# A change to a kernel

A Trainium2 kernel in Tile. Each change is traced through the code before it is run; then its result is given, and at the end why.

## The inputs

From the reference program:

~~~python
D_MODEL = 1024
BATCH = 1
SEQ = 2048
DEPTH = 1
D_MIX = D_MODEL
ATTN_HEAD_DIM = 64
ATTN_HEADS = (D_MIX // 2) // ATTN_HEAD_DIM
ATTN_WIDTH = ATTN_HEADS * ATTN_HEAD_DIM
DILATED_PATTERNS = ((128, 1), (512, 4), (2048, 16))
ALIBI_MAX_BIAS = 8.0
HGRN_KEY_DIM = 128
HGRN_VAL_DIM = 128
HGRN_HEADS = (D_MIX - ATTN_WIDTH) // HGRN_VAL_DIM
HGRN_WIDTH = HGRN_HEADS * HGRN_VAL_DIM
HGRN_FDIM = HGRN_HEADS * HGRN_KEY_DIM
HGRN_CHUNK = 64
IN_SPLITS = (ATTN_WIDTH, ATTN_WIDTH, ATTN_WIDTH, HGRN_FDIM, HGRN_FDIM, HGRN_FDIM, HGRN_WIDTH, HGRN_WIDTH)
D_IN = 3 * ATTN_WIDTH + 3 * HGRN_FDIM + 2 * HGRN_WIDTH
N_EXPERTS = 16
CAPACITY_FACTOR = 2
D_FF_EXPERT = D_MODEL
NORM_EPS = 1e-6
NEG_INF = -1e30
kernel_name = "hybrid_dilated_attn_hgrn2_ecmoe"
_drawn_inputs = setup_inputs
def setup_inputs(seed: int = 0) -> dict:
    key = jax.random.key(seed)
    ks = jax.random.split(key, 16)
    f32 = jnp.float32
    nrm = lambda k, shape, fan_in: jax.random.normal(k, shape, f32) * (fan_in ** -0.5)
    gain = lambda k, shape: 1.0 + 0.02 * jax.random.normal(k, shape, f32)
    return {
        "x": jax.random.normal(ks[0], (BATCH, SEQ, D_MODEL), f32),
        "norm1_w": gain(ks[1], (DEPTH, D_MODEL)),
        "w_in": nrm(ks[2], (DEPTH, D_MODEL, D_IN), D_MODEL),
        "attn_q_norm_w": gain(ks[3], (DEPTH, ATTN_HEAD_DIM)),
        "attn_k_norm_w": gain(ks[4], (DEPTH, ATTN_HEAD_DIM)),
        "hgrn_lb_fwd": 1.0 + 0.1 * jax.random.normal(ks[5], (DEPTH + 1, HGRN_FDIM), f32),
        "hgrn_lb_bwd": 1.0 + 0.1 * jax.random.normal(ks[6], (DEPTH + 1, HGRN_FDIM), f32),
        "hgrn_out_norm_w": gain(ks[7], (DEPTH, HGRN_VAL_DIM)),
        "w_out": nrm(ks[8], (DEPTH, D_MIX, D_MODEL), D_MIX),
        "norm2_w": gain(ks[9], (DEPTH, D_MODEL)),
        "w_router": nrm(ks[10], (DEPTH, D_MODEL, N_EXPERTS), D_MODEL),
        "w_expert_gate": nrm(ks[11], (DEPTH, N_EXPERTS, D_MODEL, D_FF_EXPERT), D_MODEL),
        "w_expert_up": nrm(ks[12], (DEPTH, N_EXPERTS, D_MODEL, D_FF_EXPERT), D_MODEL),
        "w_expert_down": nrm(ks[13], (DEPTH, N_EXPERTS, D_FF_EXPERT, D_MODEL), D_FF_EXPERT),
    }
def setup_inputs(seed=0):
    import zlib
    import numpy as np
    out = dict(_drawn_inputs(seed))
    spreads = {}
    factors = {'norm1_w': 3.321,
     'attn_q_norm_w': 8.0,
     'attn_k_norm_w': 8.0,
     'hgrn_lb_fwd': 8.0,
     'hgrn_lb_bwd': 8.0,
     'hgrn_out_norm_w': 4.904,
     'norm2_w': 3.984}
    for name, (base, spread) in spreads.items():
        noise = np.random.default_rng([zlib.crc32(name.encode()), seed]).standard_normal(out[name].shape)
        drawn = base * np.exp(spread * noise) if base else spread * noise
        out[name] = jnp.asarray(drawn.astype(out[name].dtype))
    for name, factor in factors.items():
        out[name] = (out[name] * factor).astype(out[name].dtype)
    return out
~~~

## The kernel

This version passes the check below. Parts that the changes do not touch are left out, as marked.

~~~python
import math
from contextlib import ExitStack, contextmanager
import concourse.bass as bass
import concourse.tile as tile
from concourse import mybir
from concourse._compat import with_exitstack
import concourse._compat as _compat
def _warn_once_fixed(msg, *args, **kwargs):
    kwargs.pop("level", None)
_compat.warn_once_per_call_stack = _warn_once_fixed
_compat.log.warn_once_per_call_stack = _warn_once_fixed
try:
    import concourse.bass as _b
    _b.log.warn_once_per_call_stack = _warn_once_fixed
except Exception:
    pass
F32 = mybir.dt.float32
F32R = mybir.dt.float32r
BF = mybir.dt.bfloat16
I32 = mybir.dt.int32
U8 = mybir.dt.uint8
AF = mybir.ActivationFunctionType
OP = mybir.AluOpType
AX = mybir.AxisListType
PSUM = bass.MemoryType.PSUM
S, D, DIN = 2048, 1024, 4096
NT = S // 128
KC = D // 128
EPS = 1e-6
def dram_ap(t, off, ap):
    return bass.AP(tensor=t.tensor, offset=t.offset + off, ap=[list(a) for a in ap])
@with_exitstack
def encoder_layer(ctx, tc, x, norm1_w, w_in, q_norm_w, k_norm_w, lb_f, lb_b, o_norm_w, w_out,
                  norm2_w, w_router, w_gate, w_up, w_down, out):
    nc = tc.nc
    pe, act, dve, pool, sp = nc.tensor, nc.scalar, nc.vector, nc.gpsimd, nc.sync
    class Lane:
        def __init__(self, base):
            self.p = base
        @contextmanager
        def __call__(self):
            saved, tc.cur_priority = tc.cur_priority, self.p
            yield
            self.p, tc.cur_priority = tc.cur_priority, saved
    first, feed, mixer, fill = Lane(0), Lane(1 << 20), Lane(2 << 20), Lane(3 << 20)
    def scratch(name, shape, dt=F32):
        return nc.dram_tensor(name, shape, dt, kind="Internal").ap()
    lo_d = scratch("lo_d", (KC, 128, S))
    qk_d = scratch("qk_d", (4, S, 256))
    v_d = scratch("v_d", (S, 512))
    pf_d = scratch("pf_d", (4, 3, 128, S))
    pt_d = scratch("pt_d", (4, S, 256))
    num_d = scratch("num_d", (3, S, 8, 66))
    mix_d = scratch("mix_d", (S, D))
    h2_d = scratch("h2_d", (S, D))
    out_r = out.rearrange("b s d -> (b s) d")
    consts = ctx.enter_context(tc.tile_pool(name="consts", bufs=1))
    psctx = ExitStack()
    ps = psctx.enter_context(tc.tile_pool(name="ps", bufs=1, space=PSUM))
    def pm():
        return ps.tile([128, 512], F32, name="pm", bufs=2)
    def pa():
        return ps.tile([128, 512], F32, name="pa", bufs=2)
    def pb():
        return ps.tile([128, 512], F32, name="pb", bufs=2)
    def pn(shape):
        return ps.tile(shape, F32, name="pn", bufs=2)
    act.preload_act_table_set("natural_log_exp_and_others")
    ji = consts.tile([128, 128], I32, name="ji")
    pool.iota(ji, pattern=[[1, 128]], base=0, channel_multiplier=-1)
    ident = consts.tile([128, 128], F32, name="ident")
    dve.tensor_scalar(ident, ji, 0.0, None, op0=OP.is_equal)
    w1c = consts.tile([128, KC], F32, name="w1c")
    pool.dma_start(w1c, norm1_w.rearrange("o (k p) -> p (o k)", p=128))
    rst = consts.tile([128, 4, 128], F32, name="rst")
# ... lines 76 to 78 left out
    afh = consts.tile([128, 2, 16, 8], F32, name="afh")
    def rsqrt(y, a, tmp):
        act.activation(y, a, AF.Ln)
        act.activation(y, y, AF.Exp, scale=-0.5)
        dve.tensor_mul(tmp, y, y)
        dve.scalar_tensor_tensor(tmp, tmp, -0.5, a, op0=OP.mult, op1=OP.mult)
        dve.scalar_tensor_tensor(y, tmp, 1.5, y, op0=OP.add, op1=OP.mult)
    rctx = ExitStack()
    htp = rctx.enter_context(tc.tile_pool(name="htp", bufs=1, side="right"))
    hth = htp.tile([128, KC, S], F32R, name="hth")
    ring = rctx.enter_context(tc.tile_pool(name="ring", bufs=1, side="right"))
    xctx = ExitStack()
    xp = xctx.enter_context(tc.tile_pool(name="xp", bufs=1))
    def phase0(g):
        xs = []
        for i in range(4):
            t = g * 4 + i
            xt = xp.tile([128, D], F32, name="xt", bufs=8)
            sp.dma_start(xt, x[0, t * 128:(t + 1) * 128, :])
            xs.append(xt)
        ss = xp.tile([128, 4], F32, name="ss", bufs=2)
        y = xp.tile([128, 4], F32, name="ssy", bufs=2)
        tm = xp.tile([128, 4], F32, name="sst", bufs=2)
        for i in range(4):
            junk = xp.tile([128, D], F32, name="junk", bufs=2)
            act.activation(junk, xs[i], AF.Square, accum_out=ss[:, i:i + 1])
        dve.tensor_scalar(ss, ss, 1.0 / D, EPS, op0=OP.mult, op1=OP.add)
        rsqrt(y, ss, tm)
        for i in range(4):
            dve.tensor_scalar(xs[i], xs[i], y[:, i:i + 1], None, op0=OP.mult)
        for k in range(KC):
            p = (pa, pb)[k % 2]()
            for i in range(4):
                pe.transpose(p[:, i * 128:(i + 1) * 128], xs[i][:, k * 128:(k + 1) * 128], ident)
            sl = slice(g * 512, (g + 1) * 512)
            act.activation(hth[:, k, sl], p, AF.Copy, scale=w1c[:, k:k + 1])
            lo = xp.tile([128, 512], F32R, name="lo", bufs=4)
            dve.scalar_tensor_tensor(lo, p, w1c[:, k:k + 1], hth[:, k, sl].bitcast(F32),
                                     op0=OP.mult, op1=OP.subtract)
            sp.dma_start(lo_d[k, :, sl], lo.bitcast(F32))
    AQ, AK, AV, HQ, HF, HB, HI, HG = [512 * i for i in range(8)]
    def prep(cols, kc):
        raw = ring.tile([128, 2, 128], F32, name="wraw", bufs=5)
        hi = ring.tile([128, 256], F32R, name="whi", bufs=11)
        lo = ring.tile([128, 256], F32R, name="wlo", bufs=11)
        sp.dma_start(raw, dram_ap(w_in, kc * 128 * DIN + cols[0], [[DIN, 128], [cols[1] - cols[0], 2], [1, 128]]))
        raw = raw.rearrange("p b c -> p (b c)")
        act.activation(hi, raw, AF.Copy)
        dve.tensor_sub(lo, raw, hi.bitcast(F32))
        return hi, lo
    def evac_qk(u):
        stage = {}
        def f(i, p):
            if i % 4 == 0:
                stage[0] = ring.tile([128, 4, 256], F32, name="ast", bufs=2)
            st = stage[0]
            act.activation(st[:, i % 4, :], p[:, :256], AF.Copy)
            if i % 4 == 3:
                g = i // 4
                ss = ring.tile([128, 4, 4], F32, name="ass", bufs=2)
                y = ring.tile([128, 4, 4], F32, name="asy", bufs=2)
                tm = ring.tile([128, 4, 4], F32, name="asm", bufs=2)
                for i2 in range(0, 4, 2):
                    sq = ring.tile([128, 2, 256], F32, name="asq", bufs=1)
                    act.activation(sq, st[:, i2:i2 + 2, :], AF.Square)
                    dve.tensor_reduce(ss[:, i2:i2 + 2], sq.rearrange("p i (j c) -> p i j c", c=64), axis=AX.X, op=OP.add)
                dve.tensor_scalar(ss, ss, 1.0 / 64, EPS, op0=OP.mult, op1=OP.add)
                rsqrt(y, ss, tm)
                sv = st.rearrange("p i (j c) -> p i j c", c=64)
                dve.tensor_mul(sv, sv, y[:, :, :, None].to_broadcast([128, 4, 4, 64]))
                sp.dma_start(qk_d[u, g * 512:(g + 1) * 512, :].rearrange("(i p) c -> p i c", p=128), st)
        return f
    def evac_to(dst):
        def f(i, p):
            t = ring.tile([128, 256], F32, name="est", bufs=3)
            act.activation(t, p[:, :256], AF.Copy)
            sp.dma_start(dst(i), t)
        return f
    def project(cols, kind, ev):
        with feed():
            pieces = [prep(cols, kc) for kc in range(KC)]
        for g in range(8):
            lot = []
            with feed():
                for k2 in range(4):
                    t = ring.tile([128, 2, 256], F32R, name="hlo", bufs=9)
                    sp.dma_start(t.bitcast(F32), lo_d.rearrange("k p s -> p k s")[:, k2 * 2:k2 * 2 + 2, g * 256:(g + 1) * 256])
                    lot.append(t)
            for b in range(2):
                bs = slice(b * 128, (b + 1) * 128)
                with fill():
                    p = pm()
                    o = p[:, :256]
                    for kc in range(KC):
# ... lines 173 to 175 left out
                        if kind == "t":
                            l, r = (hs[:, bs], ls[:, bs]), (hi, lo)
                        else:
                            l, r = (hi[:, bs], lo[:, bs]), (hs, ls)
                        pe.matmul(o, l[0], r[0], start=kc == 0, stop=False)
                        pe.matmul(o, l[0], r[1], start=False, stop=False)
                        pe.matmul(o, l[1], r[0], start=False, stop=kc == KC - 1)
                with feed():
                    if kind == "t":
                        ev(g * 2 + b, p)
                    else:
                        ev((b, g), p)
    def unit_qk(u):
        project([AQ + 128 * u, AK + 128 * u], "t", evac_qk(u))
    def unit_v(i):
        project([AV + 256 * i, AV + 256 * i + 128], "t",
                evac_to(lambda t: v_d[t * 128:(t + 1) * 128, i * 256:(i + 1) * 256]))
    def unit_vg(h):
        project([HI + 128 * h, HG + 128 * h], "t", evac_to(lambda t: pt_d[h, t * 128:(t + 1) * 128, :]))
    def unit_f(cols, hs, js):
        project(cols, "f", evac_to(lambda bg: pf_d[hs[bg[0]], js[bg[0]], :, bg[1] * 256:(bg[1] + 1) * 256]))
    def unit_qf(h):
        unit_f([HQ + 128 * h, HF + 128 * h], (h, h), (0, 1))
    def unit_b(h):
        unit_f([HB + 128 * h, HB + 128 * h + 128], (h, h + 1), (2, 2))
    LEVELS = (64, 32, 16, 8, 4, 2, 1)
    def hg_setup(p):
        T = {}
        T["E"] = p.tile([128, S + 1], F32, name="gE", bufs=1)
        T["Ek"] = p.tile([128, S], F32, name="gEk", bufs=1)
        T["Sb"] = p.tile([128, 16, 128], F32, name="gSb", bufs=1)
        T["Sf"] = [p.tile([128, 128], F32, name=f"gSf{i}", bufs=1) for i in range(2)]
        T["Tb"] = p.tile([128, 16], F32, name="gTb", bufs=1)
        T["eT"] = p.tile([128, 16], F32, name="geT", bufs=1)
        tmp = p.tile([128, 3, 32], I32, name="gmt", bufs=1)
        prt, col, xr = (tmp[:, i, :] for i in range(3))
        pool.iota(prt, pattern=[[0, 32]], base=0, channel_multiplier=1)
        pool.iota(col, pattern=[[1, 32]], base=0, channel_multiplier=0)
# ... lines 214 to 216 left out
        for m in (8, 4, 2, 1, 0):
            mk = p.tile([128, 32], U8, name=f"mk_{m}", bufs=1)
# ... lines 219 to 222 left out
        raw = p.tile([128, 2, 2, 4], F32, name="lbraw", bufs=1)
# ... lines 224 to 226 left out
        mx = p.tile([128, 2, 4], F32, name="lbmx", bufs=1)
# ... lines 228 to 231 left out
        lb = T["lb"] = p.tile([128, 2, 4], F32, name="lb", bufs=1)
        om = T["om"] = p.tile([128, 2, 4], F32, name="om", bufs=1)
# ... lines 234 to 237 left out
        T["lom"] = p.tile([128, 2, 4], F32, name="lom", bufs=1)
        dve.tensor_scalar(T["lom"], om, 1e-19, None, op0=OP.max)
        act.activation(T["lom"], T["lom"], AF.Ln)
        T["ow"] = p.tile([128, 128], F32, name="ow", bufs=1)
        pool.dma_start(T["ow"], dram_ap(o_norm_w, 0, [[0, 128], [1, 128]]))
        return T
    def ch(t):
        return t.rearrange("p (c i) -> p c i", c=4)
    def hg_head(p, T, h):
        E, Ek, Sb, Sf, Tb, eT = (T[k] for k in ("E", "Ek", "Sb", "Sf", "Tb", "eT"))
        def load_v(g):
            vt = p.tile([128, 4, 128], F32, name="vt", bufs=2)
            sp.dma_start(vt, dram_ap(pt_d, (h * S + g * 512) * 256, [[256, 128], [128 * 256, 4], [1, 128]]))
            return vt
        def gates(g, d):
            z = p.tile([128, 512], F32, name="gz", bufs=3)
            sp.dma_start(z, pf_d[h, 1 + d, :, g * 512:(g + 1) * 512])
            l1 = p.tile([128, 512], F32, name="gz", bufs=3)
            dve.tensor_scalar(z, z, 40.0, -40.0, op0=OP.min, op1=OP.max)
            act.activation(l1, z, AF.Exp)
            act.activation(l1, l1, AF.Ln, bias=1.0)
            dve.tensor_sub(z, z, l1)
            act.activation(z, z, AF.Exp)
            act.activation(z, z, AF.Ln, bias=T["lb"][:, d, h:h + 1], scale=T["om"][:, d, h:h + 1])
            return z, l1
        def trans(kd):
            pt = pb()
            for c in range(4):
                pe.transpose(pt[:, c * 128:(c + 1) * 128], kd[:, c * 128:(c + 1) * 128], ident)
            kt = p.tile([128, 512], F32, name="gkt", bufs=1)
            act.activation(kt, pt, AF.Copy)
            return kt
        def umm(pu, kt, vt):
            for c in range(4):
                pe.matmul(pu[:, c * 128:(c + 1) * 128], kt[:, c * 128:(c + 1) * 128], vt[:, c, :],
                          start=True, stop=True)
            return pu
        dve.memset(Sb[:, 15, :], 0.0)
        dve.memset(E[:, 0:S + 1:128], 0.0)
        for g in (3, 2, 1, 0):
# ... lines 278 to 287 left out
            kd = p.tile([128, 512], F32, name="gkd", bufs=2)
            act.activation(kd, Ek[:, a:a + 512], AF.Exp)
            pu = umm(pb(), trans(kd), vt)
            for c in (3, 2, 1, 0):
                cc = g * 4 + c
                if cc:
                    dve.scalar_tensor_tensor(Sb[:, cc - 1, :], Sb[:, cc, :], eT[:, cc:cc + 1],
                                             pu[:, c * 128:(c + 1) * 128], op0=OP.mult, op1=OP.add)
        dve.memset(Sf[0], 0.0)
        for g in range(4):
# ... lines 298 to 301 left out
            q = p.tile([128, 512], F32, name="gq", bufs=1)
            sp.dma_start(q, pf_d[h, 0, :, sl])
            gt = p.tile([128, 4, 128], F32, name="gg", bufs=1)
            sp.dma_start(gt, dram_ap(pt_d, (h * S + a) * 256 + 128, [[256, 128], [128 * 256, 4], [1, 128]]))
            z, l1 = gates(g, 0)
            P = p.tile([128, 512], F32, name="gP", bufs=2)
            Pk = p.tile([128, 512], F32, name="gPk", bufs=1)
            ef = p.tile([128, 4], F32, name="gef", bufs=2)
            dve.tensor_tensor_scan(P, rst, z, 0.0, OP.mult, OP.add)
            act.activation(ef, P[:, 127::128], AF.Exp)
            dve.scalar_tensor_tensor(Pk, l1, T["lom"][:, 0, h:h + 1], P, op0=OP.subtract, op1=OP.add)
            def silu(t):
                s = p.tile([128, 512], F32, name="gts", bufs=2)
                dve.tensor_scalar(s, t, -40.0, None, op0=OP.max)
                act.activation(s, s, AF.Exp, scale=-1.0)
                act.activation(s, s, AF.Ln, bias=1.0)
                act.activation(s, s, AF.Exp, scale=-1.0)
                dve.tensor_mul(t, t, s)
            silu(q)
            kd = p.tile([128, 512], F32, name="gkd", bufs=2)
            tf = ch(P)[:, :, 127:128].to_broadcast([128, 4, 128])
            dve.tensor_tensor(ch(kd), tf, ch(Pk), op=OP.subtract)
            act.activation(kd, kd, AF.Exp)
            pu = umm(pn([128, 512]), trans(kd), vt)
            A = p.tile([128, 4, 128], F32, name="gA", bufs=1)
            C = p.tile([128, 4, 32], F32, name="gC", bufs=1)
            def level(m):
                d = p.tile([128, 2, 512], F32, name="gd", bufs=3)
                if m == 0:
                    act.activation(d[:, 0], l1, AF.Exp, scale=-1.0, bias=T["lom"][:, 0, h:h + 1])
                    dve.tensor_sub(d[:, 1], Ekg, Eg)
                    act.activation(d[:, 1], d[:, 1], AF.Exp)
                    dve.tensor_add(d[:, 0], d[:, 0], d[:, 1])
                    return d[:, 0], q
                def v(t):
                    return t.rearrange("p (g i) -> p g i", i=2 * m)
                n = 256 // m
                d1, d2 = v(d[:, 0]), v(d[:, 1])
                rP = v(P)[:, :, m - 1:m].to_broadcast([128, n, m])
                rE = v(Eg)[:, :, m:m + 1].to_broadcast([128, n, m])
                dve.tensor_tensor(d1[:, :, :m], rP, v(Pk)[:, :, :m], op=OP.subtract)
                dve.tensor_tensor(d1[:, :, m:], v(Ekg)[:, :, m:], rE, op=OP.subtract)
                dve.tensor_tensor(d2[:, :, :m], rE, v(Eg)[:, :, :m], op=OP.subtract)
                dve.tensor_tensor(d2[:, :, m:], v(P)[:, :, m:], rP, op=OP.subtract)
                act.activation(d, d, AF.Exp)
                dve.tensor_mul(d[:, 1], d[:, 1], q)
                return d[:, 0], d[:, 1]
            pA = pa()
            for m in (64, 32):
                k_, q_ = level(m)
                for c in range(4):
                    if m == 64:
                        s = slice(c * 128, (c + 1) * 128)
                        pe.matmul(pA[:, s], k_[:, s], q_[:, s], start=True, stop=True)
                    else:
                        for j in range(4):
                            s = slice(c * 128 + 32 * j, c * 128 + 32 * j + 32)
                            t = slice(c * 128 + 32 * (j ^ 1), c * 128 + 32 * (j ^ 1) + 32)
                            pe.matmul(pA[32 * j:32 * j + 32, t], k_[:, s], q_[:, t], start=True, stop=True)
            act.activation(A, ch(pA), AF.Copy)
            for ms in ((16, 8, 4), (2, 1, 0)):
                pC = pa()[:, :384].rearrange("p (l c t) -> p l c t", l=3, c=4)
                for i, m in enumerate(ms):
                    k_, q_ = level(m)
                    for c in range(4):
                        for j in range(4):
                            s = slice(c * 128 + 32 * j, c * 128 + 32 * j + 32)
                            pe.matmul(pC[32 * j:32 * j + 32, i, c, :], k_[:, s], q_[:, s], start=True, stop=True)
                for i, m in enumerate(ms):
                    if m == 16:
                        act.activation(C, pC[:, i], AF.Copy)
                    else:
                        dve.copy_predicated(C, T["mask"][m][:, None, :].to_broadcast([128, 4, 32]), pC[:, i])
            for j in range(4):
                s = slice(32 * j, 32 * j + 32)
                act.activation(A[s, :, s], C[s], AF.Copy)
            silu(gt.rearrange("p c v -> p (c v)"))
            dve.tensor_mul(gt, gt, T["ow"][:, None, :].to_broadcast([128, 4, 128]))
            qa = p.tile([128, 512], F32, name="gqa", bufs=1)
            qb = p.tile([128, 512], F32, name="gqb", bufs=1)
            act.activation(qa, P, AF.Exp)
            dve.tensor_mul(qa, qa, q)
            tb = Tb[:, g * 4:g * 4 + 4, None].to_broadcast([128, 4, 128])
            dve.tensor_tensor(ch(qb), tb, ch(Eg), op=OP.subtract)
            act.activation(qb, qb, AF.Exp)
            dve.tensor_mul(qb, qb, q)
            po = pb()
            for c in range(4):
                cc = g * 4 + c
                s = slice(c * 128, (c + 1) * 128)
                last = cc == 15
                pe.matmul(po[:, s], A[:, c, :], vt[:, c, :], start=True, stop=False)
                if not last:
                    pe.matmul(po[:, s], qb[:, s], Sb[:, cc, :], start=False, stop=cc == 0)
                if cc:
                    pe.matmul(po[:, s], qa[:, s], Sf[cc % 2], start=False, stop=True)
                if not last:
                    dve.scalar_tensor_tensor(Sf[(cc + 1) % 2], Sf[cc % 2], ef[:, c:c + 1], pu[:, s],
                                             op0=OP.mult, op1=OP.add)
            sq = p.tile([128, 512], F32, name="gsq", bufs=1)
            act.activation(sq, po, AF.Square)
            ss = p.tile([128, 4], F32, name="gss", bufs=2)
            y = p.tile([128, 4], F32, name="gsy", bufs=2)
            tm = p.tile([128, 4], F32, name="gsm", bufs=2)
            dve.tensor_reduce(ss, ch(sq), axis=AX.X, op=OP.add)
            dve.tensor_scalar(ss, ss, 1.0 / 128, EPS, op0=OP.mult, op1=OP.add)
            rsqrt(y, ss, tm)
            o = p.tile([128, 4, 128], F32, name="go", bufs=1)
            for c in range(4):
                dve.scalar_tensor_tensor(o[:, c], po[:, c * 128:(c + 1) * 128], y[:, c:c + 1], gt[:, c],
                                         op0=OP.mult, op1=OP.mult)
            sp.dma_start(dram_ap(mix_d, a * D + 512 + h * 128, [[D, 128], [128 * D, 4], [1, 128]]), o)
    def att_setup(p):
        T = {}
        dl = p.tile([128, 256], F32, name="dl", bufs=1)
        T["ad"], T["mk"] = [], []
        for v, (base, w) in enumerate(((-64, 256), (0, 128))):
            a = p.tile([128, w], F32, name=f"ad{v}", bufs=1)
            pool.iota(dl[:, :w], pattern=[[1, w]], base=base, channel_multiplier=-1,
                      allow_small_or_imprecise_dtypes=True)
            dve.tensor_scalar(a, dl[:, :w], -1.0, None, op0=OP.mult)
            dve.tensor_tensor(a, a, dl[:, :w], op=OP.max)
            m = p.tile([128, w], F32, name=f"mk{v}", bufs=1)
# ... lines 425 to 427 left out
        wq = p.tile([128, 1], F32, name="wq", bufs=1)
        wk = p.tile([128, 1], F32, name="wk", bufs=1)
        for s in range(2):
            pool.dma_start(wq[s * 64:(s + 1) * 64, :], q_norm_w.rearrange("o d -> d o"))
            pool.dma_start(wk[s * 64:(s + 1) * 64, :], k_norm_w.rearrange("o d -> d o"))
        dve.tensor_scalar(wq, wq, -0.125, None, op0=OP.mult)
        T["wq"], T["wk"] = wq, wk
        return T
    def att_head(p, T, h):
        u, s2 = h // 2, h % 2
        slope = 2.0 ** -(h + 1)
        qs = p.tile([128, S], F32R, name="qs", bufs=1)
        kh = p.tile([128, S], F32R, name="kh", bufs=1)
        kl = p.tile([128, S], F32R, name="kl", bufs=1)
        for g in range(4):
            x4 = p.tile([128, 2, 4, 2, 64], F32, name="x4", bufs=2)
            for j in range(2):
                for dup in range(2):
                    sp.dma_start(x4[:, j, :, dup, :],
                                 dram_ap(qk_d, (u * S + g * 512) * 256 + 128 * j + 64 * s2,
                                         [[256, 128], [128 * 256, 4], [1, 64]]))
            sl = slice(g * 512, (g + 1) * 512)
            for j in range(2):
                pt = pb()
                for i in range(4):
                    pe.transpose(pt[:, i * 128:(i + 1) * 128],
                                 x4[:, j, i].rearrange("p d c -> p (d c)"), ident)
                if j == 0:
                    act.activation(qs[:, sl], pt, AF.Copy, scale=T["wq"])
                    dve.scalar_tensor_tensor(qs[64:, sl], pt[64:], T["wq"][64:], qs[64:, sl].bitcast(F32),
                                             op0=OP.mult, op1=OP.subtract)
                else:
                    act.activation(kh[:, sl], pt, AF.Copy, scale=T["wk"])
                    dve.scalar_tensor_tensor(kl[:, sl], pt, T["wk"], kh[:, sl].bitcast(F32),
                                             op0=OP.mult, op1=OP.subtract)
        def block(pat, n0, units, w, tab, vp, nst, pnum):
            pS = pa()
            ex = p.tile([128, 512], F32, name="ex", bufs=4)
            pT = pb()
            eT = p.tile([128, 512], F32, name="eT", bufs=2)
            for j, (q0, dil, k0, lo, hi, blk) in enumerate(units):
                qa = qs[:, q0:q0 + dil * 127 + 1:dil]
                c = slice(j * w + lo, j * w + hi)
                e = k0 + dil * (hi - lo - 1) + 1
                pe.matmul(pS[:, c], qa, kh[:, k0:e:dil], start=True, stop=False)
                pe.matmul(pS[:, c], qa, kl[:, k0:e:dil], start=False, stop=True)
                m = nst[:, n0 % 4 + j, 65:66]
                dve.tensor_tensor_reduce(ex[:, c], pS[:, c], tab[:, lo:hi], 1.0, 3e38, OP.add, OP.min, m)
                act.activation(ex[:, c], ex[:, c], AF.Exp, bias=m, scale=-1.0)
            pieces = []
            for j, un in enumerate(units):
                for lo, nk, b in un[5]:
                    c = j * w + lo // 128 * 128
                    pe.transpose(pT[:nk, c:c + 128], ex[:, j * w + lo:j * w + lo + nk], ident)
                    if pieces and pieces[-1][0] == nk:
                        pieces[-1][2] = c + 128
                    else:
                        pieces.append([nk, c, c + 128])
            for nk, c0, c1 in pieces:
                if len(pieces) == 1 and n0 % 8 < 6:
                    dve.tensor_copy(eT[:nk, c0:c1], pT[:nk, c0:c1])
                else:
                    act.activation(eT[:nk, c0:c1], pT[:nk, c0:c1], AF.Copy)
            for j, un in enumerate(units):
                nb = len(un[5])
                for i, (lo, nk, b) in enumerate(un[5]):
                    c = j * w + lo // 128 * 128
                    pe.matmul(pnum[:, n0 % 4 + j, :], eT[:nk, c:c + 128], vp[:nk, b, :],
                              start=i == 0, stop=i == nb - 1)
        for pat, dil in enumerate((1, 4, 16)):
            L = S // dil
            tw, v = ((256, 0), (256, 0), (128, 1))[pat]
            tab = p.tile([128, 256], F32, name="tab", bufs=2)
            dve.scalar_tensor_tensor(tab[:, :tw], T["ad"][v], slope * dil, T["mk"][v], op0=OP.mult, op1=OP.add)
            voff = 64 * h
            vp = p.tile([128, 20 if pat == 1 else 17, 65], F32, name="vp", bufs=2)
            dve.memset(vp[:, :, 64:65], 1.0)
            units = []
            if pat == 2:
                sp.dma_start(vp[:, :16, :64], dram_ap(v_d, voff, [[16 * 512, 128], [512, 16], [1, 64]]))
                for r in range(16):
                    units.append((r, dil, r, 0, 128, [(0, 128, r)]))
            else:
                nb, ld = L // 128, dil * 512
                for r in range(dil):
                    o, b0 = voff + r * 512, r * (nb + 1)
                    sp.dma_start(vp[:64, b0, :64], dram_ap(v_d, o, [[ld, 64], [1, 64]]))
                    sp.dma_start(vp[:, b0 + 1:b0 + nb, :64],
                                 dram_ap(v_d, o + 64 * ld, [[ld, 128], [128 * ld, nb - 1], [1, 64]]))
                    sp.dma_start(vp[:64, b0 + nb, :64], dram_ap(v_d, o + (L - 64) * ld, [[ld, 64], [1, 64]]))
                    for i in range(nb):
                        lo, hi = (64 if i == 0 else 0), (192 if i == nb - 1 else 256)
                        blk = [(lo, 128 - lo, b0 + i), (128, hi - 128, b0 + i + 1)]
                        units.append((r + dil * 128 * i, dil, r + dil * (128 * i - 64 + lo), lo, hi, blk))
            per = 2 if pat < 2 else 4
            for n4 in range(0, 16, 4):
                nst = p.tile([128, 4, 66], F32, name="nst", bufs=4)
                pnum = pn([128, 512])[:, :260].rearrange("p (j c) -> p j c", j=4)
                for n in range(n4, n4 + 4, per):
                    block(pat, n, units[n:n + per], 512 // per, tab, vp, nst, pnum)
                act.activation(nst[:, :, :65], pnum, AF.Copy)
                first_row, rows = ((n4 * 128, (1, 128)), (n4 // 4, (4, 512)), (n4, (16, 1)))[pat]
                sp.dma_start(dram_ap(num_d, (pat * S + first_row) * 528 + h * 66,
                                     [[rows[0] * 528, 128], [rows[1] * 528, 4], [1, 66]]), nst)
        for g in range(4):
            cb = p.tile([128, 4, 3, 66], F32, name="cb", bufs=2)
            for pt in range(3):
                sp.dma_start(cb[:, :, pt, :], dram_ap(num_d, (pt * S + g * 512) * 528 + h * 66,
                                                      [[528, 128], [128 * 528, 4], [1, 66]]))
            w = p.tile([128, 4, 3], F32, name="cw", bufs=2)
            dn = p.tile([128, 4, 3], F32, name="cd", bufs=2)
            m8 = p.tile([128, 4], F32, name="cm", bufs=2)
            d8 = p.tile([128, 4], F32, name="cdd", bufs=2)
            mv = cb[:, :, :, 65]
            dve.tensor_reduce(m8, mv, axis=AX.X, op=OP.min)
            dve.tensor_tensor(w, m8[:, :, None].to_broadcast([128, 4, 3]), mv, op=OP.subtract)
            act.activation(w, w, AF.Exp)
            dve.tensor_mul(dn, w, cb[:, :, :, 64])
            dve.tensor_reduce(d8, dn, axis=AX.X, op=OP.add)
            dve.reciprocal(d8, d8)
            dve.tensor_mul(w, w, d8[:, :, None].to_broadcast([128, 4, 3]))
            nv = cb[:, :, :, :64]
            dve.tensor_mul(nv, nv, w[:, :, :, None].to_broadcast([128, 4, 3, 64]))
            ao = p.tile([128, 4, 64], F32, name="ao", bufs=2)
            dve.tensor_add(ao, cb[:, :, 0, :64], cb[:, :, 1, :64])
            dve.tensor_add(ao, ao, cb[:, :, 2, :64])
            sp.dma_start(dram_ap(mix_d, g * 512 * D + h * 64, [[D, 128], [128 * D, 4], [1, 64]]), ao)
    def op_setup(op):
        T = {"op": op}
        T["wh"] = op.tile([128, KC, D], F32R, name="woh", bufs=1)
        T["wl"] = op.tile([128, KC, D], F32R, name="wol", bufs=1)
        T["wr"] = op.tile([128, KC, 16], F32, name="wr", bufs=1)
        sp.dma_start(T["wr"], w_router[0].rearrange("(k p) e -> p k e", p=128))
        T["w2"] = op.tile([128, D], F32, name="w2", bufs=1)
        sp.dma_start(T["w2"], dram_ap(norm2_w, 0, [[0, 128], [1, D]]))
        for k in (4, 5, 6, 7, 0, 1, 2, 3):
            raw = op.tile([128, D], F32, name="oxt", bufs=3)
            sp.dma_start(raw, w_out[0, k * 128:(k + 1) * 128, :])
            act.activation(T["wh"][:, k, :], raw, AF.Copy)
            dve.tensor_sub(T["wl"][:, k, :], raw, T["wh"][:, k, :].bitcast(F32))
        return T
    def op_mm(T, c, half, src, bank):
        op = T["op"]
        r = slice(c * 128, (c + 1) * 128)
        with feed():
            mt = op.tile([128, 512], F32, name="mx", bufs=2)
            sp.dma_start(mt, mix_d[r, half * 512:(half + 1) * 512])
            xt = op.tile([128, D], F32, name="oxt", bufs=3)
            sp.dma_start(xt, src[r, :])
            mh = op.tile([128, 4, 128], F32R, name="mh", bufs=2)
            ml = op.tile([128, 4, 128], F32R, name="ml", bufs=2)
        with fill():
            pt = bank()
            for k in range(4):
                pe.transpose(pt[:, k * 128:(k + 1) * 128], mt[:, k * 128:(k + 1) * 128], ident)
        with feed():
            ptv = pt.rearrange("p (k t) -> p k t", k=4)
            act.activation(mh, ptv, AF.Copy)
            dve.tensor_sub(ml, ptv, mh.bitcast(F32))
# ... lines 587 to 597 left out
        with feed():
            sp.dma_start(out_r[r, :], xt)
        return xt
    def op_tile(T, c):
        op = T["op"]
        r = slice(c * 128, (c + 1) * 128)
        xt = op_mm(T, c, 0, out_r, pa)
        ss = op.tile([128, 1], F32, name="oss", bufs=2)
        y = op.tile([128, 1], F32, name="osy", bufs=2)
        tm = op.tile([128, 1], F32, name="osm", bufs=2)
        h2 = op.tile([128, D], F32, name="h2", bufs=2)
        act.activation(h2, xt, AF.Square, accum_out=ss)
        dve.tensor_scalar(ss, ss, 1.0 / D, EPS, op0=OP.mult, op1=OP.add)
        rsqrt(y, ss, tm)
        dve.scalar_tensor_tensor(h2, xt, y, T["w2"], op0=OP.mult, op1=OP.mult)
        sp.dma_start(h2_d[r, :], h2)
        ht = op.tile([128, KC, 128], F32, name="ht", bufs=2)
        for q in range(2):
            pt = pb()
            for k in range(4):
                pe.transpose(pt[:, k * 128:(k + 1) * 128], h2[:, (q * 4 + k) * 128:(q * 4 + k + 1) * 128], ident)
            act.activation(ht[:, q * 4:q * 4 + 4, :], pt.rearrange("p (k t) -> p k t", k=4), AF.Copy)
        pl = pn([128, 512])
        for k in range(KC):
            pe.matmul(pl[:, :16], ht[:, k, :], T["wr"][:, k, :], start=k == 0, stop=k == KC - 1)
        mx = op.tile([128, 1], F32, name="omx", bufs=2)
        lg = op.tile([128, 16], F32, name="olg", bufs=2)
        sm = op.tile([128, 1], F32, name="osum", bufs=2)
        dve.tensor_reduce(mx, pl[:, :16], axis=AX.X, op=OP.max, negate=True)
        act.activation(lg, pl[:, :16], AF.Exp, bias=mx, accum_out=sm)
        dve.reciprocal(sm, sm)
        dve.tensor_scalar(afh[:, c % 2, :, c // 2], lg, sm, None, op0=OP.mult)
    with first():
        for g in range(4):
# ... lines 632 to 634 left out
    def heads(u):
        with mixer():
            for h in (2 * u, 2 * u + 1):
                att_head(ap_, AT, h)
# ... lines 639 to 641 left out
    with mixer():
        gp = gctx.enter_context(tc.tile_pool(name="hgp", bufs=1))
        G = hg_setup(gp)
# ... lines 645 to 661 left out
    with mixer():
        ap_ = actx.enter_context(tc.tile_pool(name="attp", bufs=1))
        AT = att_setup(ap_)
# ... lines 665 to 673 left out
    op = octx.enter_context(tc.tile_pool(name="op", bufs=1, side="right"))
    with feed():
        OT = op_setup(op)
# ... lines 677 to 686 left out
    rt = ctx.enter_context(tc.tile_pool(name="rt", bufs=1))
    wp = ctx.enter_context(tc.tile_pool(name="wp", bufs=1))
    CAP = 256
    blk = rt.tile([128, 128], F32, name="blk", bufs=1)
    tri = rt.tile([128, 128], F32, name="tri", bufs=1)
    e1 = rt.tile([128, 128], I32, name="e1", bufs=1)
    e2 = rt.tile([128, 128], I32, name="e2", bufs=1)
    pool.iota(e1, pattern=[[0, 128]], base=0, channel_multiplier=1)
    pool.iota(e2, pattern=[[1, 128]], base=0, channel_multiplier=0)
    dve.tensor_scalar(e1, e1, 3, None, op0=OP.logical_shift_right)
    dve.tensor_scalar(e2, e2, 3, None, op0=OP.logical_shift_right)
    dve.tensor_tensor(blk, e1, e2, op=OP.is_equal)
    dve.tensor_scalar(tri, ji, 0.0, None, op0=OP.is_gt)
    dve.tensor_mul(tri, tri, blk)
    NB = 15
    kk = rt.tile([128, NB, 3], I32, name="kk", bufs=1)
# ... lines 703 to 705 left out
    ones2 = rt.tile([128, 256], F32, name="ones2", bufs=1)
    dve.memset(ones2, 1.0)
    iot = rt.tile([128, CAP], F32, name="iot", bufs=1)
    pool.iota(iot, pattern=[[1, CAP]], base=0, channel_multiplier=0, allow_small_or_imprecise_dtypes=True)
    iotb = rt.tile([128, CAP], BF, name="iotb", bufs=1)
    dve.tensor_copy(iotb, iot)
    vals = rt.tile([128, 2, 128, 5], BF, name="vals", bufs=1)
    tid = rt.tile([128, 2, 16, 8], F32, name="tid", bufs=1)
    for hf in range(2):
# ... lines 715 to 717 left out
    pid = rt.tile([128, 256], F32, name="pid", bufs=1)
    pool.iota(pid, pattern=[[0, 256]], base=0, channel_multiplier=1, allow_small_or_imprecise_dtypes=True)
    dve.tensor_copy(vals[:, :, :, 1], pid.rearrange("p (f e) -> p f e", f=2))
    V = rt.tile([128, 256], F32, name="V", bufs=1)
    pV = pb()
    for hf in range(2):
        pe.transpose(pV[:, hf * 128:(hf + 1) * 128], afh[:, hf].rearrange("p e s -> p (e s)"), ident)
    dve.tensor_copy(V, pV[:, :256])
    cand = rt.tile([128, 3], I32, name="cand", bufs=2)
    cur = rt.tile([128, 1], I32, name="cur", bufs=2)
    dve.memset(cur, 0)
    dve.tensor_copy(cand, kk[:, 0, :])
    junk = rt.tile([128, 256], BF, name="rjunk", bufs=1)
    for i in range(NB):
        cnt = rt.tile([128, 3], F32, name="cnt", bufs=2)
# ... lines 733 to 737 left out
        pk = rt.tile([128, 1], F32, name="pk", bufs=2)
        g3 = rt.tile([128, 3], F32, name="g3", bufs=2)
        dve.tensor_scalar(g3, pc[:, :3], CAP - 0.5, 0.0, op0=OP.is_gt, op1=OP.add, accum_out=pk)
        pki = rt.tile([128, 1], I32, name="pki", bufs=2)
        dve.tensor_scalar(pki, pk, float(1 << (28 - 2 * i)), None, op0=OP.mult)
        nc2 = rt.tile([128, 1], I32, name="cur", bufs=2)
        dve.tensor_tensor(nc2, cur, pki, op=OP.bitwise_or)
        cur = nc2
        if i + 1 < NB:
            cand = rt.tile([128, 3], I32, name="cand", bufs=2)
            dve.tensor_tensor(cand, kk[:, i + 1, :], cur.to_broadcast([128, 3]), op=OP.bitwise_or)
    tau = cur.bitcast(F32)
    gt = rt.tile([128, 256], F32, name="gt", bufs=1)
    eq = rt.tile([128, 256], F32, name="eq", bufs=1)
    n2 = rt.tile([128, 2], F32, name="n2", bufs=1)
# ... lines 753 to 757 left out
    re = rt.tile([128, 256], F32, name="re", bufs=1)
    dve.tensor_tensor_scan(re, ones2, eq, 0.0, OP.mult, OP.add)
    need = rt.tile([128, 1], F32, name="need", bufs=1)
# ... lines 761 to 765 left out
    pos = rt.tile([128, 256], F32, name="pos", bufs=1)
# ... lines 767 to 769 left out
    off = rt.tile([128, 1], F32, name="off", bufs=1)
# ... lines 771 to 774 left out
    for hf in range(2):
        pe.transpose(pT[:, hf * 128:(hf + 1) * 128], pos[:, hf * 128:(hf + 1) * 128], ident)
    post = rt.tile([128, 256], F32, name="post", bufs=1)
    dve.tensor_copy(post, pT[:, :256])
    av = afh.rearrange("p f e s -> p f (e s)")
    r1 = rt.tile([128, 2, 128], F32, name="r1", bufs=1)
# ... lines 781 to 787 left out
    mp = ctx.enter_context(tc.tile_pool(name="mp", bufs=1, side="right"))
    mps = ctx.enter_context(tc.tile_pool(name="mps", bufs=1, space=PSUM))
    def pt2():
        return mps.tile([128, 512], F32, name="mpt", bufs=2)
    def lists(e):
        pl = pt2()
        n = 0
        for hf in range(2):
            for sg in range(8):
                col = e * 8 + sg
                oh = mp.tile([128, CAP], BF, name="oh", bufs=3)
# ... lines 799 to 803 left out
        lv = mp.tile([128, 2, 8], F32, name="lv", bufs=2)
        plv = pl[:, :16].rearrange("p (s c) -> p s c", s=2)
        dve.tensor_copy(lv[:, :, :5], plv[:, :, :5])
        ix = mp.tile([128, 2], I32, name="ix", bufs=3)
        gt_ = mp.tile([128, 2], F32, name="gate", bufs=3)
# ... lines 809 to 812 left out
    def gather(ix):
        xg = []
        for s in range(2):
            t = mp.tile([128, D], F32, name="xg", bufs=3)
            pool.indirect_dma_start(out=t, out_offset=None, in_=h2_d,
                                    in_offset=bass.IndirectOffsetOnAxis(ap=ix[:, s:s + 1], axis=0))
            xg.append(t)
        return xg
    def xt_of(xg):
        xh = mp.tile([128, KC, 256], F32R, name="xh", bufs=2)
        xl = mp.tile([128, KC, 256], F32R, name="xl", bufs=2)
        for kq in range(4):
            p = pt2()
            for j in range(4):
                k, s = kq * 2 + j // 2, j % 2
                pe.transpose(p[:, j * 128:(j + 1) * 128], xg[s][:, k * 128:(k + 1) * 128], ident)
            pv_ = p.rearrange("p (k t) -> p k t", k=2)
            act.activation(xh[:, kq * 2:kq * 2 + 2, :], pv_, AF.Copy)
            dve.tensor_sub(xl[:, kq * 2:kq * 2 + 2, :], pv_, xh[:, kq * 2:kq * 2 + 2, :].bitcast(F32))
        return xh, xl
    raws = {}
    def w_raw(e, kind, i):
        t = wp.tile([128, 2048], F32, name="mraw", bufs=3)
        if kind < 2:
            src = (w_gate, w_up)[kind]
            sp.dma_start(t.rearrange("p (k c) -> p k c", k=KC),
                         src[0, e, :, i * 256:(i + 1) * 256].rearrange("(k p) c -> p k c", p=128))
        else:
            sp.dma_start(t.rearrange("p (f c) -> p f c", f=2),
                         w_down[0, e, i * 256:(i + 1) * 256, :].rearrange("(f p) c -> p f c", p=128))
        return t
    def w_split(e, kind, b):
# ... lines 845 to 851 left out
        hi = wp.tile([128, KC, 128], F32R, name="mhi", bufs=6)
        lo = wp.tile([128, KC, 128], F32R, name="mlo", bufs=6)
# ... lines 854 to 856 left out
    def expert(e, xh, xl, ix, gate):
        hh = mp.tile([128, KC, 256], F32R, name="hh", bufs=1)
        hl = mp.tile([128, KC, 256], F32R, name="hl", bufs=1)
        for fb in range(KC):
            p = mps.tile([128, 512], F32, name="mpg", bufs=2)
# ... lines 862 to 868 left out
            sg = mp.tile([128, 256], F32, name="sg", bufs=2)
# ... lines 870 to 873 left out
        py = [mps.tile([128, 512], F32, name="mpy", bufs=4) for _ in range(4)]
# ... lines 875 to 885 left out
        for s in range(2):
            yt = mp.tile([128, D], F32, name="yt", bufs=2)
# ... lines 888 to 891 left out
    def ready(e):
        ix, gate = lists(e)
        return (*xt_of(gather(ix)), ix, gate)
# ... lines 895 to 900 left out
_INS = ["x", "norm1_w", "w_in", "attn_q_norm_w", "attn_k_norm_w", "hgrn_lb_fwd", "hgrn_lb_bwd",
        "hgrn_out_norm_w", "w_out", "norm2_w", "w_router", "w_expert_gate", "w_expert_up", "w_expert_down"]
_OUTS = [((1, S, D), "float32")]
def kernel(**inputs):
# ... lines 905 to 911 left out
    for name in _INS:
        a = _np.ascontiguousarray(inputs[name])
        arrays[f"in_{name}_dram"] = a
        args.append(nc.dram_tensor(f"in_{name}_dram", a.shape, _mybir.dt.from_np(a.dtype), kind="ExternalInput").ap())
    for i, (shape, dtype) in enumerate(_OUTS):
        dt = _mybir.dt.from_np(_np.dtype(dtype))
        args.append(nc.dram_tensor(f"out_{i}_dram", shape, dt, kind="ExternalOutput").ap())
# ... lines 919 to 923 left out
~~~

## The check

Each version is built for the chip and then run in the instruction-level simulator with its race detector on. The run must end, and the outputs must be finite and agree with the reference within bounds. A version can fail by a data race, a semaphore race, a deadlock, NaN or inf, wrong values, a read of memory that it has not written, or a refusal by the build. The simulator fills memory that was never written with NaN and refuses most reads of bytes that still belong to an earlier tile. Tile gives a tile its slot at its first write; tiles of one tag take their slots in the order in which the code first writes them, while other ready work may be reordered; a deadlock over slots is found when the kernel is built.

## Change 1, to the kernel above

~~~diff
--- before.py
+++ after.py
@@ -50,7 +50,7 @@
     v_d = scratch("v_d", (S, 512))
     pf_d = scratch("pf_d", (4, 3, 128, S))
     pt_d = scratch("pt_d", (4, S, 256))
-    num_d = scratch("num_d", (3, S, 8, 66))
+    num_d = scratch("num_d", (2, 8, S, 66))
     mix_d = scratch("mix_d", (S, D))
     h2_d = scratch("h2_d", (S, D))
     out_r = out.rearrange("b s d -> (b s) d")
@@ -440,18 +440,16 @@
         kh = p.tile([128, S], F32R, name="kh", bufs=1)
         kl = p.tile([128, S], F32R, name="kl", bufs=1)
         for g in range(4):
-            x4 = p.tile([128, 2, 4, 2, 64], F32, name="x4", bufs=2)
-            for j in range(2):
-                for dup in range(2):
-                    sp.dma_start(x4[:, j, :, dup, :],
-                                 dram_ap(qk_d, (u * S + g * 512) * 256 + 128 * j + 64 * s2,
-                                         [[256, 128], [128 * 256, 4], [1, 64]]))
             sl = slice(g * 512, (g + 1) * 512)
             for j in range(2):
-                pt = pb()
+                x4 = p.tile([128, 4, 64], F32, name="x4", bufs=4)
+                sp.dma_start(x4, dram_ap(qk_d, (u * S + g * 512) * 256 + 128 * j + 64 * s2,
+                                         [[256, 128], [128 * 256, 4], [1, 64]]))
+                pt = (pa, pb)[j]()
                 for i in range(4):
-                    pe.transpose(pt[:, i * 128:(i + 1) * 128],
-                                 x4[:, j, i].rearrange("p d c -> p (d c)"), ident)
+                    for hf in range(2):
+                        pe.matmul(pt[hf * 64:hf * 64 + 64, i * 128:(i + 1) * 128], x4[:, i, :], ident,
+                                  start=True, stop=True)
                 if j == 0:
                     act.activation(qs[:, sl], pt, AF.Copy, scale=T["wq"])
                     dve.scalar_tensor_tensor(qs[64:, sl], pt[64:], T["wq"][64:], qs[64:, sl].bitcast(F32),
@@ -494,6 +492,7 @@
                     c = j * w + lo // 128 * 128
                     pe.matmul(pnum[:, n0 % 4 + j, :], eT[:nk, c:c + 128], vp[:nk, b, :],
                               start=i == 0, stop=i == nb - 1)
+        own = p.tile([128, 16, 66], F32, name="own", bufs=2)
         for pat, dil in enumerate((1, 4, 16)):
             L = S // dil
             tw, v = ((256, 0), (256, 0), (128, 1))[pat]
@@ -521,37 +520,42 @@
                         units.append((r + dil * 128 * i, dil, r + dil * (128 * i - 64 + lo), lo, hi, blk))
             per = 2 if pat < 2 else 4
             for n4 in range(0, 16, 4):
-                nst = p.tile([128, 4, 66], F32, name="nst", bufs=4)
+                if pat < 2:
+                    nst = p.tile([128, 4, 66], F32, name="nst", bufs=4)
+                else:
+                    nst = own[:, n4:n4 + 4, :]
                 pnum = pn([128, 512])[:, :260].rearrange("p (j c) -> p j c", j=4)
                 for n in range(n4, n4 + 4, per):
                     block(pat, n, units[n:n + per], 512 // per, tab, vp, nst, pnum)
                 act.activation(nst[:, :, :65], pnum, AF.Copy)
-                first_row, rows = ((n4 * 128, (1, 128)), (n4 // 4, (4, 512)), (n4, (16, 1)))[pat]
-                sp.dma_start(dram_ap(num_d, (pat * S + first_row) * 528 + h * 66,
-                                     [[rows[0] * 528, 128], [rows[1] * 528, 4], [1, 66]]), nst)
-        for g in range(4):
-            cb = p.tile([128, 4, 3, 66], F32, name="cb", bufs=2)
-            for pt in range(3):
-                sp.dma_start(cb[:, :, pt, :], dram_ap(num_d, (pt * S + g * 512) * 528 + h * 66,
-                                                      [[528, 128], [128 * 528, 4], [1, 66]]))
-            w = p.tile([128, 4, 3], F32, name="cw", bufs=2)
-            dn = p.tile([128, 4, 3], F32, name="cd", bufs=2)
-            m8 = p.tile([128, 4], F32, name="cm", bufs=2)
-            d8 = p.tile([128, 4], F32, name="cdd", bufs=2)
-            mv = cb[:, :, :, 65]
-            dve.tensor_reduce(m8, mv, axis=AX.X, op=OP.min)
-            dve.tensor_tensor(w, m8[:, :, None].to_broadcast([128, 4, 3]), mv, op=OP.subtract)
-            act.activation(w, w, AF.Exp)
-            dve.tensor_mul(dn, w, cb[:, :, :, 64])
-            dve.tensor_reduce(d8, dn, axis=AX.X, op=OP.add)
-            dve.reciprocal(d8, d8)
-            dve.tensor_mul(w, w, d8[:, :, None].to_broadcast([128, 4, 3]))
-            nv = cb[:, :, :, :64]
-            dve.tensor_mul(nv, nv, w[:, :, :, None].to_broadcast([128, 4, 3, 64]))
-            ao = p.tile([128, 4, 64], F32, name="ao", bufs=2)
-            dve.tensor_add(ao, cb[:, :, 0, :64], cb[:, :, 1, :64])
-            dve.tensor_add(ao, ao, cb[:, :, 2, :64])
-            sp.dma_start(dram_ap(mix_d, g * 512 * D + h * 64, [[D, 128], [128 * D, 4], [1, 64]]), ao)
+                if pat < 2:
+                    first_row, rows = ((n4 * 128, (1, 128)), (n4 // 4, (4, 512)))[pat]
+                    sp.dma_start(dram_ap(num_d, ((pat * 8 + h) * S + first_row) * 66,
+                                         [[rows[0] * 66, 128], [rows[1] * 66, 4], [1, 66]]), nst)
+        cb = p.tile([128, 2, 16, 66], F32, name="cb", bufs=1)
+        for pat in range(2):
+            sp.dma_start(cb[:, pat], dram_ap(num_d, (pat * 8 + h) * S * 66, [[16 * 66, 128], [66, 16], [1, 66]]))
+        parts = [cb[:, 0], cb[:, 1], own]
+        w = p.tile([128, 3, 16], F32, name="cw", bufs=2)
+        m8 = p.tile([128, 16], F32, name="cm", bufs=2)
+        d8 = p.tile([128, 16], F32, name="cd", bufs=2)
+        dn = p.tile([128, 16], F32, name="cdd", bufs=2)
+        dve.tensor_tensor(m8, cb[:, 0, :, 65], cb[:, 1, :, 65], op=OP.min)
+        dve.tensor_tensor(m8, m8, own[:, :, 65], op=OP.min)
+        for i, t in enumerate(parts):
+            dve.tensor_sub(w[:, i], m8, t[:, :, 65])
+        act.activation(w, w, AF.Exp)
+        dve.tensor_mul(d8, w[:, 0], cb[:, 0, :, 64])
+        for i in (1, 2):
+            dve.tensor_mul(dn, w[:, i], parts[i][:, :, 64])
+            dve.tensor_add(d8, d8, dn)
+        dve.reciprocal(d8, d8)
+        dve.tensor_mul(w, w, d8[:, None, :].to_broadcast([128, 3, 16]))
+        for i, t in enumerate(parts):
+            dve.tensor_mul(t[:, :, :64], t[:, :, :64], w[:, i, :, None].to_broadcast([128, 16, 64]))
+        for t in parts[:2]:
+            dve.tensor_add(own[:, :, :64], own[:, :, :64], t[:, :, :64])
+        sp.dma_start(dram_ap(mix_d, h * 64, [[16 * D, 128], [D, 16], [1, 64]]), own[:, :, :64])
     def op_setup(op):
         T = {"op": op}
         T["wh"] = op.tile([128, KC, D], F32R, name="woh", bufs=1)
~~~

### Trace

1. The diff, hunk by hunk.
   - `num_d`: shape becomes (2, 8, S, 66).
   - q/k load: `x4` becomes [128,4,64] with bufs=4. The PSUM tile alternates between `pa` and `pb`, and eight matmuls against `ident` replace four transposes.
   - `own`: a new [128,16,66] tag with bufs=2.
   - n4 loop: for pat 2, `nst` is a view of `own`, and the DMA to `num_d` runs only for pat 0 and 1.
   - Combine: `cb` becomes [128,2,16,66] with bufs=1, `cw`/`cm`/`cd`/`cdd` are reshaped, and `ao` and the g loop are gone. One DMA goes to `mix_d`.

2. Does the new matmul produce what the transpose did? `x4[:, i, :]` is lhsT with K=128 tokens and M=64 channels, and `ident` is the moving operand with N=128. Output [c,t] = sum over p of x4[p,c]·I[p,t] = x4[t,c]. For hf=0 it lands on partitions 0-63, for hf=1 on 64-127. The old operand was `"p d c -> p (d c)"` with two copies of the channels, so both halves held the same c. Layout equal.

3. Is that matmul legal? Both operands are F32 in SBUF, the output is [64,128] fp32, and its start partition is 0 or 64, both allowed column tile positions. Columns i=3 reach 384..511, the end of one 2 KiB bank. K is the full 128 rows, so there is one row tile and the row-tile collision does not arise. Multiplying by 1 and adding zeros needs finite inputs, and `qk_d` holds normalised finite values.

4. Do the repeated `start=True` flags destroy anything? For i=1, hf=0 the flag clears the written bits of quadrants 0 and 1 over the whole bank, i=0 columns included. The Trainium skill's PSUM page says only bits are cleared, never data, and nothing here accumulates afterwards (`stop=True` on each). All 128 partitions × 512 columns are written before `act.activation(qs[:, sl], pt, ...)`. Closed.

5. Can the banks run out or lock? The pools are pm, pa, pb, pn at 2 each, 8 banks, unchanged. g=0: j=0 takes a pa slot, j=1 a pb slot. g=2, j=0 needs the pa slot of g=0, released by the ScalarE copy and the DVE subtract into `qs[64:]`, which depend on nothing later. The first `pS` in `block` takes pa after g=3. No holder waits on a later pa tile. `x4` needs 8 tiles over 4 slots; g=2, j=0 reuses that of g=0, j=0, freed by its eight matmuls.

6. Does `num_d` addressing stay inside and agree? Write: `((pat * 8 + h) * S + first_row) * 66`, rows stepping by rows[0], rows[1].
   - pat 0, n4=12: first_row 1536, plus 128·3 + 127 = 2047.
   - pat 1, n4=4: units 4..7 have r=1, i=0..3 and query rows 1+4p+512i. The code gives first_row 1, steps (4,512), last row 1+508+1536 = 2045. For n4=12, r=3, the last is 2047.
   - Each pattern covers 2048 rows once. The read `[[16 * 66, 128], [66, 16], [1, 66]]` covers rows 16p+i, up to 2047. Largest head and pattern: (15·2048+2047)·66+65 is the last element of the tensor.

7. Is the read of `num_d` ordered after the writes? All four writes per pattern come earlier in code, on the same DRAM tensor and overlapping the read range. Tile records RAW by access history and generates the DMA semaphores. Each (pat, h) plane is written and read once per head, and no other head touches it. A shared queue gives no completion order, so the tracked dependency is what closes this.

8. Does `own` have the same row mapping? pat 2 unit r has q0=r, dil=16, so partition p is query r+16p. `nst = own[:, n4:n4 + 4, :]` and index `n0 % 4 + j` with n0=n4 gives own index n4+j = r. So own[p,r] is row 16p+r, as in `cb[p, pat, r]`. The store `[[16 * D, 128], [D, 16], [1, 64]]` writes row 16p+i, columns h·64..+63; the last is row 2047. Match.

9. Is every byte of `own` written before use? Column 65: `m` of `tensor_tensor_reduce`, for n=0,4,8,12 and j=0..3, all 16. Columns 0..64: `act.activation(nst[:, :, :65], pnum, AF.Copy)`, four times four. Complete. The tile() call precedes the pat loop, but the slot is given at the first write in pat 2. Head h+2 reuses the slot after head h's `mix_d` store; `cb` of head h+1 waits for head h's multiplies and adds. Both waits point backwards.

10. Does the combine compute the same? m8 = minimum of the three column-65 values, w = m8 - m_i, then Exp with an argument ≤ 0. d8 = Σ w·den with all three parts (`w[:, 0]`, then i=1,2). Its reciprocal scales w, the numerators are scaled, then `own` gains cb0 and cb1. `dn` is rewritten for i=2 after its add, and Tile orders the same-engine RAW and WAR. The in-place multiply leaves columns 64 and 65 alone, and they were read earlier. `w[:, i, :, None]` has shape [128,16,1] before the broadcast to 64. At least one w is 1, so the denominator is positive.

11. Name clashes? The second `for pat in range(2)` and the local `w` come after all `block` calls, which take `pat` and `w` as parameters. `parts` and `t` do not feed any closure.

12. Is there room? Per partition in `attp`: x4 8192 to 4096, cb 6336 to 8448, own +8448, ao -2048, small tiles 256 to 768. Net +4928 bytes. Totals while ring lives:
   - consts about 4128, hth 65536, ring 59776: 129440.
   - attp: setup 4104, qs/kh/kl 24576, ex 8192, eT 4096, tab 2048, vp 10400, nst 4224, x4 4096, own 8448, cb 8448, small 768: 79400.
   - Sum 208840 against about 208 KiB, leaving about 4,000 bytes before slight padding.
   
   With `op` (about 111 KB) in place of hth and ring the sum is smaller. The hgp pool, about 75 KB, could not share that space with the old attp either. The omitted consts and `att_setup` lines are not counted, and the pool closings are among lines left out. It fits on the printed lines, with a thin margin.

13. Do the mix_d stores disturb the later reads? `op_mm` reads `mix_d[r, half * 512:...]`, and row block c now depends on all eight heads' single stores instead of one g store each. All precede it in code for half 0 as far as printed; the calling lines are left out. A wider strided footprint can only add backward dependencies. The DMA has 2048 runs of 256 B on 128 partitions, far below 65,535 per engine.

14. Weighing. No fault found. The riskiest new access is the use of `own` beside `cb` under one row mapping, closed by `units.append((r, dil, r, 0, 128, [(0, 128, r)]))` against the 16-row stride of the `cb` load and of the store. The residual risk is the SBUF total of step 12. The forecast is that the version passes.

Verdict before the run: it passes the check (chance of passing: 87 in 100).

### Result

The version passed the check.

## Why change 1 passed

A near version was refused by the build:

~~~text
AssertionError: matmul: the stationary operand (lhsT) lowers to [[256, 128], [0, 2], [1, 64]], which must be a [K, M] pattern with exactly one free dimension (got 3 dims including the partition dim); slice or rearrange lhsT so its free dims merge (the compiler back end: "RHS AP can only have one free dimension")
  line 922, in kernel: encoder_layer(tc, *args)
  line 667, in encoder_layer: heads(0)
  line 640, in heads: att_head(ap_, AT, h)
  line 450, in att_head: pe.transpose(pt[:, i * 128:(i + 1) * 128], x4[:, i, None, :].to_broadcast([128, 2, 64]), ident)
~~~

From that version to this one:

~~~diff
--- before.py
+++ after.py
@@ -448,5 +448,7 @@
                 pt = (pa, pb)[j]()
                 for i in range(4):
-                    pe.transpose(pt[:, i * 128:(i + 1) * 128], x4[:, i, None, :].to_broadcast([128, 2, 64]), ident)
+                    for hf in range(2):
+                        pe.matmul(pt[hf * 64:hf * 64 + 64, i * 128:(i + 1) * 128], x4[:, i, :], ident,
+                                  start=True, stop=True)
                 if j == 0:
                     act.activation(qs[:, sl], pt, AF.Copy, scale=T["wq"])
~~~

The place most easily broken is the q/k load. `x4` no longer holds the channels twice, yet `qs`, `kh` and `kl` still need them on partitions 0-63 and 64-127.

The near version made the second copy by broadcasting the operand, `x4[:, i, None, :].to_broadcast([128, 2, 64])`. The build refused it: lhsT lowers to `[[256, 128], [0, 2], [1, 64]]`, two free dimensions, and the message requires exactly one. That rule decides the case and comes from the message; a stride of 0 does not merge with `[1, 64]`.

Here `x4[:, i, :]` is one run of 64, and the duplication moves to the output, `pt[hf * 64:hf * 64 + 64, i * 128:(i + 1) * 128]`. Each half starts at a column tile position, and the two halves cover all 128 partitions. In the kernel before the change, two DMAs per j filled both `dup` halves, so `"p d c -> p (d c)"` merged into one run of 128.

Repeated `start=True` in one bank clears written bits only (PSUM page), and nothing accumulates afterwards.

In the combine, `own[p, r]` is row 16p+r, the same row that the `cb` load and the `mix_d` store address.

On a chip. No chip run of this version is shown, and a pass in the simulator leaves that open.

The trace in hindsight. The forecast was right. Steps 2 to 4 decided it for the transposes, step 8 for the combine. Step 3 tested the output partitions and the bank, but never the one-free-dimension rule on lhsT that stopped the near version.

Step 12 is false in "The hgp pool, about 75 KB": the printed tiles alone add up to 80868 bytes. Its attp sum of 79400 and total of 208840 recount correctly. It leaned on left-out lines for the pool closings and the rest of consts, and step 13 did so for the calls of `op_mm`. The pass settles, for the build and the simulator, the doubts about space and about the order of the `mix_d` stores before their reads.

To carry over. When a duplicated SBUF tile feeding a transpose is replaced by a broadcast or by several matmuls, check that lhsT still lowers to exactly one free dimension and that the outputs together fill every partition read later.
